# A change to a kernel

A Trainium2 kernel in Tile for eight cores. Each change is traced through the code before it is run; then its result is given, and at the end why.

## The inputs

From the reference program:

~~~python
D_MODEL = 1024
BATCH = 1
SEQ = 512
DEPTH = 2
CHUNK = 64
N_EVEN = (DEPTH + 1) // 2
N_ODD = DEPTH // 2
D_MIX = D_MODEL
D_A = D_MIX // 2
A_HEADS = 8
A_HEAD_DIM = D_A // A_HEADS
A_CONV = 4
LRU_C = 8.0
D_B = D_MIX // 2
B_GROUPS = 8
B_GROUP_DIM = D_B // B_GROUPS
SGU_BLOCK = 128
N_HEADS = 16
HEAD_DIM = D_MODEL // N_HEADS
N_PREV_CHUNKS = 8
BAND = (N_PREV_CHUNKS + 1) * CHUNK
MAX_REL = 256
N_REL = 2 * MAX_REL + 1
D_FF = 2752
FFN_CONV = 3
EPS = 1e-6
NEG_INF = -1e30
kernel_name = "hybrid_rglru_sgu_bandattn_convffn"
~~~

The reference program's inputs, by name, type and shape, before any split over the cores:

~~~text
x: bfloat16 [1, 512, 1024]
norm_ab: bfloat16 [1, 1024]
w_in_ab: bfloat16 [1, 1024, 2048]
lru_conv_w: bfloat16 [1, 4, 512]
lru_conv_b: bfloat16 [1, 512]
lru_gate_r_w: bfloat16 [1, 8, 64, 64]
lru_gate_r_b: bfloat16 [1, 512]
lru_gate_i_w: bfloat16 [1, 8, 64, 64]
lru_gate_i_b: bfloat16 [1, 512]
lru_lambda: bfloat16 [1, 512]
sgu_ln_g: bfloat16 [1, 512]
sgu_ln_b: bfloat16 [1, 512]
sgu_w: bfloat16 [1, 8, 128, 128]
sgu_b: bfloat16 [1, 8, 128]
w_out_ab: bfloat16 [1, 1024, 1024]
norm_attn: bfloat16 [1, 1024]
w_qkv: bfloat16 [1, 1024, 3072]
rel_bias: bfloat16 [1, 16, 513]
w_o: bfloat16 [1, 1024, 1024]
norm_ffn: bfloat16 [2, 1024]
ffn_w_up: bfloat16 [2, 1024, 5504]
ffn_conv_w: bfloat16 [2, 3, 5504]
ffn_conv_b: bfloat16 [2, 5504]
ffn_w_down: bfloat16 [2, 2752, 1024]
norm_final: bfloat16 [1024]
~~~

## The kernel

This version passes the check below. Parts that the changes do not touch are left out, as marked.

~~~python
from concourse import mybir
import concourse.bass as bass
from concourse.masks import make_identity
ALL8 = ("core_a", "core_b", "hbm")
GROUPS = [list(range(8))]
PIECES = [(0, 256), (256, 512)]
T = 512
KT = 8
FF = 344
FFT = [128, 128, 88]
PAD = 4
LRU_C = 8.0
EPS = 1e-6
BF = mybir.dt.bfloat16
F16 = mybir.dt.float16
F32 = mybir.dt.float32
F32R = mybir.dt.float32r
I32 = mybir.dt.int32
AF = mybir.ActivationFunctionType
ALU = mybir.AluOpType
AX = mybir.AxisListType
def input_shard_spec():
    return {
        "lru_conv_w": (None, None, ALL8),
        "lru_conv_b": (None, ALL8),
        "lru_gate_r_w": (None, ALL8, None, None),
        "lru_gate_r_b": (None, ALL8),
        "lru_gate_i_w": (None, ALL8, None, None),
        "lru_gate_i_b": (None, ALL8),
        "lru_lambda": (None, ALL8),
        "sgu_ln_g": (None, ALL8),
        "sgu_ln_b": (None, ALL8),
        "sgu_w": (None, ALL8, None, None),
        "sgu_b": (None, ALL8, None),
        "w_out_ab": (None, None, ALL8),
        "norm_attn": (None, ALL8),
        "rel_bias": (None, ALL8, None),
        "w_o": (None, None, ALL8),
        "norm_ffn": (None, ALL8),
        "ffn_w_down": (None, None, ALL8),
        "norm_final": (ALL8,),
    }
class K:
    def __init__(self, tc, ins, outs):
        self.tc = tc
        self.nc = tc.nc
        self.ins = {k: v[:] for k, v in ins.items()}
        self.out = outs[0]
    def rstd(self, out, ms):
        self.nc.gpsimd.tensor_tensor(out, ms, self.powc[:, 0:1].broadcast_to(list(ms.shape)), ALU.pow)
    def row_diag(self, j, rstd):
        nt = (PIECES[j][1] - PIECES[j][0]) // 128
        dg = self.work.tile([128, nt, 128], F32R, tag="dg", name="dg")
        for t in range(nt):
            self.nc.vector.tensor_scalar(dg[:, t, :], self.ident[:], rstd[:, t : t + 1], None, ALU.mult)
        return dg
    def row_bcast(self, rb, j, dg):
        nc = self.nc
        s, e = PIECES[j]
        n = e - s
        psb = self.ps.tile([128, n], F32, tag="misc", bufs=2, name="psb")
        for t in range(n // 128):
            nc.tensor.matmul(
                psb[:, t * 128 : (t + 1) * 128], lhsT=self.ones_r[:], rhs=dg[:, t, :], start=True, stop=True
            )
        nc.scalar.copy(rb[:, PAD + s : PAD + e], psb[:])
    def load(self):
        nc, ins = self.nc, self.ins
        W = self.wpool
        dma = nc.sync.dma_start
        x = ins["x"][0]
        self.xin = W.tile([128, 4, 1024], BF, name="xin")
        self.w_in = W.tile([128, KT, 256], BF, name="w_in")
        self.w_in16 = W.tile([128, KT, 256], F16, name="w_in16")
        self.w_out = W.tile([128, KT, 128], BF, name="w_out")
        self.w_o = W.tile([128, KT, 128], BF, name="w_o")
        self.w_qkv = W.tile([128, KT, 3, 128], BF, name="w_qkv")
        self.w_up = [W.tile([128, KT, 2, FF], BF, name=f"w_up{l}") for l in range(2)]
        self.w_dn = [W.tile([128, 3, KT, 128], BF, name=f"w_dn{l}") for l in range(2)]
        self.xs = W.tile([128, 4, 128], BF, name="xs")
        self.prA = W.tile([8, 128], BF, name="prA")
        self.prN = W.tile([8, 128], BF, name="prN")
        self.prB = W.tile([52, 128], BF, name="prB")
        self.gates = W.tile([65, 2, 64], BF, name="gates")
        self.sguw = W.tile([128, 128], BF, name="sguw")
        self.bsrow = W.tile([1, 128], BF, name="bsrow")
        self.lnb_b = W.tile([128, 64], BF, name="lnb_b")
        self.relraw = W.tile([2, 513], BF, name="relraw")
        self.reltab = W.tile([2, 640], BF, name="reltab")
        self.relr = W.tile([128, 2, 512], BF, name="relr")
        self.relw = W.tile([128, 2, 512], BF, name="relw")
        prA, prB = self.prA, self.prB
        adma = nc.scalar.dma_start
        nc.vector.memset(prA[:], 0.0)
        nc.vector.memset(prB[:], 0.0)
        for t in range(4):
            adma(out=self.xin[:, t, :], in_=x[t * 128 : (t + 1) * 128, :])
        dma(out=self.prN[:], in_=ins["norm_ab"][0].rearrange("(k p) -> k p", p=128))
        dma(out=prA[0:4, 0:64], in_=ins["lru_conv_w"][0])
        dma(out=prA[4:5, 0:64], in_=ins["lru_conv_b"])
        dma(out=prA[5:6, 0:64], in_=ins["lru_lambda"])
        dma(out=prA[6:7, 64:128], in_=ins["sgu_ln_g"])
        pid = nc.sync.partition_id()
        self.pid = pid
        wi = ins["w_in_ab"][0]
        for g, src in ((3, 3), (0, 0), (1, 2), (2, 1)):
            dma(
                out=self.w_in[:, :, g * 64 : (g + 1) * 64],
                in_=wi[:, bass.ds(pid * 64 + 512 * src, 64)].rearrange("(t p) c -> p t c", p=128),
            )
        g = nc.gpsimd.dma_start
        g(out=self.gates[0:64, 0, :], in_=ins["lru_gate_r_w"][0, 0])
        g(out=self.gates[0:64, 1, :], in_=ins["lru_gate_i_w"][0, 0])
        g(out=self.gates[64:65, 0, :], in_=ins["lru_gate_r_b"])
        g(out=self.gates[64:65, 1, :], in_=ins["lru_gate_i_b"])
        g(out=self.sguw[:], in_=ins["sgu_w"][0, 0])
        g(out=self.bsrow[:], in_=ins["sgu_b"][0])
        g(out=self.lnb_b[:], in_=ins["sgu_ln_b"].broadcast_to([128, 64]))
        dma(
            out=self.xs[:],
            in_=x[:, bass.ds(pid * 128, 128)].rearrange("(t p) c -> p t c", p=128),
        )
        dma(out=prB[48:49, :], in_=ins["norm_attn"])
        dma(out=prB[49:51, :], in_=ins["norm_ffn"])
        dma(out=prB[51:52, :], in_=ins["norm_final"].unsqueeze(0))
        wo = ins["w_out_ab"][0]
        dma(out=self.w_out[0:64, :, :], in_=wo[0:512, :].rearrange("(r p) c -> p r c", p=64))
        dma(out=self.w_out[64:128, :, :], in_=wo[512:1024, :].rearrange("(r p) c -> p r c", p=64))
        cw = ins["ffn_conv_w"].rearrange("l k (g c) -> (l k g) c", g=2)
        cb = ins["ffn_conv_b"].rearrange("l (g c) -> (l g) c", g=2)
        for t in range(3):
            off = pid * FF + t * 128
            dma(out=prB[t * 12 : t * 12 + 12, 0 : FFT[t]], in_=cw[:, bass.ds(off, FFT[t])])
            dma(out=prB[36 + t * 4 : 40 + t * 4, 0 : FFT[t]], in_=cb[:, bass.ds(off, FFT[t])])
        dma(out=self.relraw[:], in_=ins["rel_bias"][0])
        self.load_up(0)
    def load_rel(self):
        nc = self.nc
        nc.gpsimd.tensor_copy(self.reltab[:, 255:639], self.relraw[:, 512:128:-1])
        nc.gpsimd.tensor_copy(self.reltab[:, 0:255], self.relraw[:, 512:513].broadcast_to([2, 255]))
        scr = nc.dram_tensor("rel_scratch", [2, 640], BF)
        nc.sync.dma_start(out=scr[:, 0:639], in_=self.reltab[:, 0:639])
        for h in range(2):
            nc.sync.dma_start(out=self.relr[:, h, :], in_=bass.AP(scr, h * 640, [[1, 128], [1, 512]]))
        self.flip = self.wpool.tile([128, 128], BF, name="flip")
        nc.gpsimd.memset(self.flip[:], 0.0)
        nc.gpsimd.affine_select(
            out=self.flip[:], in_=self.flip[:], compare_op=ALU.not_equal, fill=1.0, base=-127,
            pattern=[[1, 128]], channel_multiplier=1,
        )
    def gated(self, after, **kw):
        d = self.nc.sync.dma_start(**kw)
        if after is not None:
            self.tc.add_manual_dep(
                d.ins, after.ins.name,
                mybir.DependencyInfo(mybir.DependencyClass.Sync, mybir.DependencyReason.DATA),
                reason="keep bulk loads behind the exchange",
            )
    def load_up(self, l, after=None):
        for g in range(2):
            self.gated(
                after,
                out=self.w_up[l][:, :, g, :],
                in_=self.ins["ffn_w_up"][l, :, bass.ds(self.pid * FF + 2752 * g, FF)].rearrange(
                    "(t p) c -> p t c", p=128
                ),
            )
    def load_dn(self, l, after=None):
        wd = self.ins["ffn_w_down"][l].rearrange("(r q) c -> q r c", q=FF)
        for t in range(3):
            self.gated(
                after, out=self.w_dn[l][0 : FFT[t], t, :, :], in_=wd[t * 128 : t * 128 + FFT[t], :, :]
            )
    def load_wo(self, after=None):
        ins = self.ins
        self.gated(after, out=self.w_o[:], in_=ins["w_o"][0].rearrange("(r p) c -> p r c", p=128))
    def load_attn(self, after=None):
        nc, ins = self.nc, self.ins
        for s in range(3):
            self.gated(
                after,
                out=self.w_qkv[:, :, s, :],
                in_=ins["w_qkv"][0, :, bass.ds(self.pid * 128 + 1024 * s, 128)].rearrange(
                    "(t p) c -> p t c", p=128
                ),
            )
    def prep(self):
        nc = self.nc
        W = self.wpool
        self.ident = W.tile([128, 128], BF, name="ident")
        make_identity(nc, self.ident[:])
        self.zw = W.tile([128, 512], BF, name="zw")
        nc.vector.memset(self.zw[:], 0.0)
    def warm(self, count):
        if count:
            ps = self.ps.tile([128, 512], F32, tag="acc", bufs=2, name="pswarm")
            for _ in range(count):
                self.nc.tensor.matmul(ps[:], lhsT=self.zw[:, 0:128], rhs=self.zw[:], start=True, stop=True)
    def prep_more(self):
        nc = self.nc
        W = self.wpool
        self.ident16 = W.tile([128, 128], F16, name="ident16")
        nc.vector.tensor_copy(self.ident16[:], self.ident[:])
        self.powc = W.tile([128, 1], F32, name="powc")
        nc.vector.memset(self.powc[:, 0:1], -0.5)
        self.tiny = W.tile([64, 1], F32, name="tiny")
        nc.vector.memset(self.tiny[:], 1e-30)
        self.ones = W.tile([128, 128], BF, name="ones")
        nc.vector.memset(self.ones[:], 1.0)
        self.mean1 = W.tile([128, 1], BF, name="mean1")
        nc.vector.memset(self.mean1[:], 1.0 / 1024)
        self.ones_r = W.tile([128, 128], F32R, name="ones_r")
        nc.vector.memset(self.ones_r[:].bitcast(F32), 1.0)
        self.xT = W.tile([128, KT, PAD + T], BF, name="xT")
        nc.vector.memset(self.xT[:, :, 0:PAD], 0.0)
        self.rb = [W.tile([128, PAD + T], F32, name=f"rb{i}") for i in range(2)]
        for b in self.rb:
            nc.vector.memset(b[:, 0:PAD], 0.0)
        self.ac = W.tile([65, T], F16, name="ac")
        nc.vector.memset(self.ac[64:65, :], 1.0)
        for st in range(2):
            nc.vector.memset(self.x_recv[st][0][:, :, 0:1], 0.0)
    def prep2(self):
        nc = self.nc
        W = self.wpool
        pst = self.ps.tile([128, 8], BF, tag="misc", bufs=2, name="pstn")
        nc.tensor.transpose(pst[:], self.prN[:], self.ident[0:8, 0:8])
        self.pn = W.tile([128, 8], F32, name="pn")
        nc.vector.tensor_copy(self.pn[:], pst[:])
    def fold(self, c0, c1):
        self.nc.vector.tensor_tensor(
            self.w_in16[:, :, c0:c1], self.w_in[:, :, c0:c1],
            self.pn[:].unsqueeze(2).broadcast_to([128, KT, c1 - c0]), ALU.mult,
        )
    def prep3(self):
        nc = self.nc
        W = self.wpool
        pst = self.ps.tile([128, 8], BF, tag="acc", bufs=2, name="pst")
        nc.tensor.transpose(pst[:], self.prA[:], self.ident[0:8, 0:8])
        self.pa = W.tile([128, 8], F32, name="pa")
        nc.vector.tensor_copy(self.pa[:], pst[:])
        pa = self.pa
        sp = W.tile([64, 8], F32, name="sp")
        lam = pa[0:64, 5:6]
        nc.vector.tensor_scalar(sp[:, 0:1], lam, -1.0, None, ALU.mult)
        nc.vector.tensor_tensor(sp[:, 3:4], lam, sp[:, 0:1], ALU.min)
        nc.vector.tensor_scalar(sp[:, 4:5], sp[:, 0:1], 0.0, None, ALU.max)
        nc.scalar.activation(sp[:, 1:2], sp[:, 3:4], AF.Exp)
        nc.scalar.activation(sp[:, 2:3], sp[:, 1:2], AF.Ln, bias=1.0)
        nc.scalar.preload_act_table_set("gelu_apprx_tanh_and_others")
        nc.vector.tensor_tensor(sp[:, 6:7], sp[:, 4:5], sp[:, 2:3], ALU.add)
        nc.vector.tensor_scalar(sp[:, 5:6], sp[:, 6:7], 0.25 * LRU_C, None, ALU.mult)
        nc.vector.tensor_scalar(sp[:, 7:8], sp[:, 6:7], -0.5 * LRU_C, None, ALU.mult)
        self.sp = sp
    def prep4(self):
        nc = self.nc
        W = self.wpool
        psw = self.ps.tile([128, 128], BF, tag="misc", bufs=2, name="psw")
        nc.tensor.transpose(psw[:], self.sguw[:], self.ident[:])
        self.swT = W.tile([128, 128], BF, name="swT")
        nc.vector.tensor_copy(self.swT[:], psw[:])
        nc.vector.memset(self.swT[64:128, 0:64], 0.0)
        psc = self.ps.tile([128, 128], F32, tag="misc", bufs=2, name="psc")
        nc.tensor.matmul(psc[64:128, :], lhsT=self.lnb_b[:], rhs=self.swT[:], start=True, stop=False)
        nc.tensor.matmul(
            psc[64:128, :], lhsT=self.ones[0:1, 0:64], rhs=self.bsrow[:], start=False, stop=True
        )
        self.sguC = W.tile([128, 128], F32, name="sguC")
        nc.vector.tensor_copy(self.sguC[64:128, :], psc[64:128, :])
    def prep_res(self):
        nc = self.nc
        self.xres = self.wpool.tile([128, T], F32, name="xres")
        psx = self.ps.tile([128, T], BF, tag="misc", bufs=2, name="psx")
        for t in range(4):
            nc.tensor.transpose(psx[:, t * 128 : (t + 1) * 128], self.xs[:, t, :], self.ident[:])
        nc.vector.tensor_copy(self.xres[:], psx[:])
        pst = self.ps.tile([128, 52], BF, tag="misc", bufs=2, name="pstb")
        nc.tensor.transpose(pst[:], self.prB[:], self.ident[0:52, 0:52])
        self.pc = self.wpool.tile([128, 52], F32, name="pc")
        nc.vector.tensor_copy(self.pc[:], pst[:])
        nc.vector.tensor_scalar(self.pc[:, 1:48:2], self.pc[:, 1:48:2], 0.5, None, ALU.mult)
    def prep_bias(self):
        nc = self.nc
        for h in range(2):
            psf = self.ps.tile([128, 512], F32, tag="up", bufs=4, name="psf")
            nc.tensor.matmul(psf[:], lhsT=self.flip[:], rhs=self.relr[:, h, :], start=True, stop=True)
            nc.scalar.activation(self.relw[:, h, :], psf[:], AF.Copy, scale=-1.0)
        nc.gpsimd.memset(self.relw[0:64, :, 448:512], 1e30)
    def first_sq(self, t, eng):
        nc = self.nc
        acc = self.ss0[:, t : t + 1]
        junk = self.work.tile([128, 1024], BF, tag="asb", name="junk")
        if eng == "a":
            nc.scalar.activation(junk[:], self.xin[:, t, :], AF.Square, scale=1.0 / 32, accum_out=acc)
        else:
            nc.vector.tensor_tensor_reduce(
                junk[:], self.xin[:, t, :], self.xin[:, t, :], 1.0 / 1024, 0.0, ALU.mult, ALU.add, acc
            )
    def first_rstd(self, j):
        t0, t1 = PIECES[j][0] // 128, PIECES[j][1] // 128
        ss = self.ss0[:, t0:t1]
        rstd = self.small.tile([128, t1 - t0], F32, tag="fn_r", name="rstd")
        self.nc.vector.tensor_scalar(ss, ss, EPS, None, ALU.add)
        self.rstd(rstd[:], ss)
        return rstd
    def first_T(self, j, tag, bufs):
        nc = self.nc
        s, e = PIECES[j]
        n = e - s
        t0, nt = s // 128, n // 128
        kpb = 1024 // n
        out = []
        for k0 in range(0, KT, kpb):
            pst = self.ps.tile([128, kpb, n], BF, tag=tag, bufs=bufs, name="pstx")
            for t in range(nt):
                for k in range(kpb):
                    nc.tensor.transpose(
                        pst[:, k, t * 128 : (t + 1) * 128],
                        self.xin[:, t0 + t, (k0 + k) * 128 : (k0 + k + 1) * 128],
                        self.ident[:],
                    )
            out.append((self.xT[:, k0 : k0 + kpb, PAD + s : PAD + e], pst))
        return out
    def mixer_mm(self, j, part):
        nc = self.nc
        s, e = PIECES[j]
        n = e - s
        nt = n // 128
        xT = self.xT
        if part == "v":
            ps = self.ps.tile([128, nt, 64], F32, tag="acc", bufs=2, name="psv")
            for t in range(nt):
                for k in range(KT):
                    nc.tensor.matmul(
                        ps[:, t, :],
                        lhsT=xT[:, k, PAD + s + t * 128 : PAD + s + (t + 1) * 128],
                        rhs=self.w_in16[:, k, 192:256],
                        start=k == 0,
                        stop=k == KT - 1,
                    )
        else:
            c0, c1, halo = (0, 128, 3) if part == "z" else (128, 192, 0)
            ps = self.ps.tile([128, n + halo], F32, tag="up", bufs=4, name="psz")
            for k in range(KT):
                nc.tensor.matmul(
                    ps[0 : c1 - c0, :], lhsT=self.w_in16[:, k, c0:c1], rhs=xT[:, k, PAD + s - halo : PAD + e],
                    start=k == 0, stop=k == KT - 1,
                )
        self.mx[j]["ps" + part] = ps
    def mixer_v(self, j, rstd):
        nc = self.nc
        s, e = PIECES[j]
        n = e - s
        nt = n // 128
        st = self.mx[j]
        W = self.work
        gv = W.tile([128, nt, 64], F32, tag="gv", name="gv")
        for t in range(nt):
            nc.scalar.activation(gv[:, t, :], st["psv"][:, t, :], AF.Gelu_apprx_tanh, scale=rstd[:, t : t + 1])
        lnst = self.keep.tile([128, nt, 6], F32, name=f"lnst{j}")
        for t in range(nt):
            nc.vector.bn_stats(lnst[:, t, :], gv[:, t, :])
        trig = self.bcast(self.ln_recv[j][:], lnst[:].rearrange("p t f -> p (t f)"))
        st["gv"] = gv
        return trig
    def mixer_conv(self, j):
        nc = self.nc
        s, e = PIECES[j]
        n = e - s
        st = self.mx[j]
        W = self.work
        rb, pa = self.rb[1], self.pa
        z = W.tile([128, n + 3], F32, tag="mz", name="mz")
        nc.vector.tensor_tensor(z[:], st["psz"][:], rb[:, PAD + s - 3 : PAD + e], ALU.mult)
        c = W.tile([64, n], F32, tag="cva", bufs=1, name="cva")
        nc.vector.tensor_scalar(c[:], z[0:64, 3 : 3 + n], pa[0:64, 3:4], pa[0:64, 4:5], ALU.mult, ALU.add)
        c2 = W.tile([64, n], F32, tag="cvb", bufs=1, name="cvb")
        nc.vector.scalar_tensor_tensor(c2[:], z[0:64, 2 : 2 + n], pa[0:64, 2:3], c[:], ALU.mult, ALU.add)
        c3 = W.tile([64, n], F32, tag="cvc", bufs=1, name="cvc")
        nc.vector.scalar_tensor_tensor(c3[:], z[0:64, 1 : 1 + n], pa[0:64, 1:2], c2[:], ALU.mult, ALU.add)
        ac = self.ac
        nc.vector.scalar_tensor_tensor(ac[0:64, s:e], z[0:64, 0:n], pa[0:64, 0:1], c3[:], ALU.mult, ALU.add)
        st["z"] = z
    def mixer_psr(self, j):
        s, e = PIECES[j]
        psr = self.ps.tile([64, 2, e - s], F32, tag="misc", bufs=2, name="psr")
        for g in range(2):
            self.nc.tensor.matmul(
                psr[:, g, :], lhsT=self.gates[:, g, :], rhs=self.ac[:, s:e], start=True, stop=True
            )
        self.mx[j]["psr"] = psr
    def mixer_gelu(self, j):
        nc = self.nc
        s, e = PIECES[j]
        n = e - s
        st = self.mx[j]
        W = self.work
        z = st["z"]
        zg = W.tile([64, n], F32, tag="mzg", name="mzg")
        nc.vector.tensor_tensor(zg[:], st["psg"][0:64, :], self.rb[1][0:64, PAD + s : PAD + e], ALU.mult)
        ga = W.tile([64, n], F32, tag="ga", name="ga")
        gu = W.tile([128, n], F32, tag="gu", name="gu")
        nc.scalar.activation(gu[64:128, :], z[64:128, 3 : 3 + n], AF.Gelu_apprx_tanh)
        nc.scalar.activation(ga[:], zg[:], AF.Gelu_apprx_tanh)
        st.update(ga=ga, gu=gu)
    def mixer_gates(self, j):
        nc = self.nc
        s, e = PIECES[j]
        n = e - s
        st = self.mx[j]
        W = self.work
        sp = self.sp
        psr = st["psr"]
        th = W.tile([64, 2, n], F32, tag="th", bufs=1, name="th")
        nc.scalar.activation(th[:], psr[:], AF.Tanh, scale=0.5)
        tt = W.tile([64, n], F32, tag="tt", bufs=1, name="tt")
        nc.scalar.activation(tt[:], th[:, 0, :], AF.Tanh, bias=sp[:, 5:6], scale=sp[:, 5:6])
        nc.scalar.preload_act_table_set("natural_log_exp_and_others")
        lg = W.tile([64, n], F32, tag="llg", bufs=1, name="llg")
        nc.scalar.activation(lg[:], tt[:], AF.Ln, bias=self.tiny[:], scale=0.25)
        a = W.tile([64, n], F32, tag="la", bufs=1, name="la")
        nc.scalar.activation(a[:], th[:, 0, :], AF.Exp, bias=sp[:, 7:8], scale=sp[:, 7:8])
        sq = W.tile([64, n], F32, tag="lsq", bufs=1, name="lsq")
        nc.scalar.activation(sq[:], lg[:], AF.Exp, scale=0.5)
        if j < len(PIECES) - 1:
            nc.scalar.preload_act_table_set("gelu_apprx_tanh_and_others")
        else:
            nc.scalar.preload_act_table_set("exp_and_others")
        st.update(th=th, a=a, sq=sq)
    def mixer_ix(self, j):
        nc = self.nc
        s, e = PIECES[j]
        n = e - s
        st = self.mx[j]
        W = self.work
        th = st["th"]
        ix = W.tile([64, n], F32, tag="lix", bufs=1, name="lix")
        nc.vector.scalar_tensor_tensor(ix[:], th[:, 1, :], 1.0, self.ac[0:64, s:e], ALU.add, ALU.mult)
        st["ix"] = ix
    def mixer_scan(self, j):
        nc = self.nc
        s, e = PIECES[j]
        n = e - s
        st = self.mx[j]
        W = self.work
        a, sq, ix = st["a"], st["sq"], st["ix"]
        ia = W.tile([64, n], F32, tag="lia", bufs=1, name="lia")
        nc.vector.scalar_tensor_tensor(ia[:], a[:], 1.0, ix[:], ALU.add, ALU.mult)
        u = W.tile([64, n], F32, tag="lu", bufs=1, name="lu")
        nc.vector.tensor_tensor(u[:], ia[:], sq[:], ALU.mult)
        self.mixer_vn(j)
        h = self.hs
        init = 0.0 if s == 0 else h[:, s - 1 : s]
        nc.vector.tensor_tensor_scan(h[:, s:e], a[:], u[:], init, ALU.mult, ALU.add)
        y = self.ypay[j]
        nc.vector.tensor_tensor(y[0:64, :], h[:, s:e], st["ga"][:], ALU.mult)
    def mixer_sgu(self, j):
        nc = self.nc
        s, e = PIECES[j]
        n = e - s
        nt = n // 128
        W = self.work
        st = self.mx[j]
        mv = self.small.tile([128, nt, 2], F32, tag="mv", name="mv")
        rv = self.ln_recv[j][:].rearrange("p r (t f) -> p r t f", f=6)
        for t in range(nt):
            self.arrived = nc.vector.bn_aggr(mv[:, t, :], rv[:, :, t, :])
        rstd = self.small.tile([128, nt], F32, tag="lnr", name="lnr")
        nc.vector.tensor_scalar(rstd[:], mv[:, :, 1], EPS, None, ALU.add)
        self.rstd(rstd[:], rstd[:])
        st["ln"] = mv, rstd
    def mixer_vn(self, j):
        nc = self.nc
        s, e = PIECES[j]
        nt = (e - s) // 128
        st = self.mx[j]
        mv, rstd = st["ln"]
        vn = self.work.tile([128, nt, 64], F16, tag="vn", name="vn")
        for t in range(nt):
            nc.vector.tensor_scalar(
                vn[:, t, :], st["gv"][:, t, :], mv[:, t, 0:1], rstd[:, t : t + 1], ALU.subtract, ALU.mult
            )
        st["vn"] = vn
    def mixer_sgu_out(self, j):
        nc = self.nc
        s, e = PIECES[j]
        n = e - s
        nt = n // 128
        W = self.work
        st = self.mx[j]
        vn = st["vn"]
        psm = self.ps.tile([128, n], F32, tag="misc", bufs=2, name="psm")
        for t in range(nt):
            nc.tensor.matmul(
                psm[64:128, t * 128 : (t + 1) * 128], lhsT=vn[:, t, :], rhs=self.swT[:], start=True, stop=True
            )
        y = self.ypay[j]
        m = W.tile([128, n], F32, tag="sgm", name="sgm")
        nc.vector.scalar_tensor_tensor(
            m[64:128, :].rearrange("p (t i) -> p t i", i=128),
            psm[64:128, :].rearrange("p (t i) -> p t i", i=128),
            self.pa[64:128, 6:7],
            self.sguC[64:128, :].unsqueeze(1).broadcast_to([64, nt, 128]),
            ALU.mult,
            ALU.add,
        )
        nc.vector.tensor_tensor(y[64:128, :], m[64:128, :], st["gu"][64:128, :], ALU.mult)
        self.bcast(self.y_recv[j][:], y)
    def sem(self):
        self.nsem += 1
        return self.cc.sems[self.nsem - 1]
    def bcast(self, recv, src):
        sem = self.sem()
        self.cc.remote_dma_broadcast_einops(
            recv, src[:], remote_sem=sem, repeat="R p f -> S p R f"
        )
        trig = self.nc.cur_bb.bb.instructions[-1]
        self.cc.wait_inc(sem, 16, acquire=[recv])
        return trig
    def proj_out(self, j, recv, w):
        nc = self.nc
        s, e = PIECES[j]
        ps = self.ps.tile([128, e - s], F32, tag="acc", bufs=2, name="pso")
        for r in range(8):
            nc.tensor.matmul(ps[:], lhsT=w[:, r, :], rhs=recv[:, r, :], start=r == 0, stop=r == 7)
        return ps
    def resid(self, j, ps, stage, gcol):
        nc = self.nc
        s, e = PIECES[j]
        n = e - s
        xr = self.xres[:, s:e]
        nc.vector.tensor_tensor(xr, xr, ps[:], ALU.add)
        g = self.pc[:, gcol : gcol + 1]
        sq = self.work.tile([128, n], BF, tag="sq", name="sq")
        nc.scalar.activation(sq[:], xr, AF.Square)
        pay = self.xpay[stage][j]
        if stage < 3:
            nc.vector.tensor_scalar(pay[:, 0 : n // 2].bitcast(BF), xr, g, None, ALU.mult)
            return sq, None
        xg = self.work.tile([128, n], BF, tag="xgf", name="xgf")
        nc.vector.tensor_scalar(xg[:], xr, g, None, ALU.mult)
        return sq, xg
    def send_x(self, j, stage, sqxg):
        nc = self.nc
        sq, xg = sqxg
        s, e = PIECES[j]
        n = e - s
        nt = n // 128
        pay = self.xpay[stage][j]
        pss = self.ps.tile([128, nt], F32, tag="misc", bufs=2, name="pss")
        for t in range(nt):
            nc.tensor.matmul(
                pss[:, t : t + 1], lhsT=sq[:, t * 128 : (t + 1) * 128], rhs=self.mean1[:],
                start=True, stop=True,
            )
        if xg is not None:
            pst = self.ps.tile([128, n], BF, tag="misc", bufs=2, name="pstf")
            for t in range(nt):
                nc.tensor.transpose(
                    pst[:, t * 128 : (t + 1) * 128], xg[:, t * 128 : (t + 1) * 128], self.ident[:]
                )
            nc.scalar.copy(pay[:, 0 : n // 2].bitcast(BF), pst[:])
        nc.vector.tensor_scalar(pay[:, n // 2 : n // 2 + nt], pss[:], EPS / 8, None, ALU.add)
        return self.bcast(self.x_recv[stage][j][:, :, 1:], pay)
    def norm_stats(self, j, stage):
# ... lines 566 to 570 left out
        ss = self.small.tile([128, nt], F32, tag="nss", name="nss")
# ... lines 572 to 574 left out
        rstd = self.small.tile([128, nt], F32, tag="nrs", name="nrs")
        self.rstd(rstd[:], ss[:])
        return rstd
    def norm_in(self, j, stage):
        recv = self.x_recv[stage][j]
        rstd = self.norm_stats(j, stage)
        if j > 0 and stage != 1:
            m = (PIECES[j - 1][1] - PIECES[j - 1][0]) // 2
            self.nc.vector.tensor_copy(recv[:, :, 0:1], self.x_recv[stage][j - 1][:, :, m : m + 1])
        return rstd
    def ffn_up(self, l, stage, pending, bulk=None):
        nc = self.nc
        rb = self.rb[stage % 2]
        W = self.work
        items = [(j, t, g) for j in range(len(PIECES)) for t in range(3) for g in range(2)]
        st = {}
        trig = {}
        def col(t, g, i):
            m = FFT[t]
            c = t * 12 + (3 * l + i) * 2 + g if i < 3 else 36 + t * 4 + 2 * l + g
            return self.pc[0:m, c : c + 1]
        def mm(i):
# ... lines 597 to 599 left out
            ps = self.ps.tile([128, n + 2], F32, tag="up", bufs=4, name="psup")
# ... lines 601 to 609 left out
        def scale(i):
# ... lines 611 to 615 left out
            z = W.tile([128, n + 2], F16, tag="fz", bufs=4, name="fz")
            nc.vector.tensor_tensor(z[0:m, :], ps[0:m, :], rb[0:m, PAD + s - 2 : PAD + e], ALU.mult)
            a = W.tile([128, n], F16, tag="fa", name="fa")
            nc.scalar.activation(
                a[0:m, :], z[0:m, 2 : 2 + n], AF.Identity, bias=col(t, g, 3), scale=col(t, g, 2)
            )
            b = W.tile([128, n], F16, tag="fb", bufs=4, name="fb")
            nc.scalar.activation(b[0:m, :], z[0:m, 1 : 1 + n], AF.Copy, scale=col(t, g, 1))
            st["z", i] = (z, a, b, n)
        def tap(i):
            _, t, g = items[i]
            m = FFT[t]
            z, a, b, n = st["z", i]
            c0 = W.tile([128, n], F16, tag="fc0", bufs=3, name="fc0")
            nc.vector.scalar_tensor_tensor(
                c0[0:m, :], z[0:m, 0:n], col(t, g, 0), a[0:m, :], ALU.mult, ALU.add
            )
            st["c0", i] = c0
        def add(i):
# ... lines 635 to 638 left out
            c = W.tile([128, n], F16, tag=f"fd{g}", bufs=3, name="fd")
# ... lines 640 to 642 left out
            if g == 0:
                th = W.tile([128, n], F32, tag="fth", name="fth")
                nc.scalar.activation(th[0:m, :], c[0:m, :], AF.Tanh, scale=0.5)
                st["th", i] = th
        def gate(i):
            _, t, g = items[i]
            m = FFT[t]
            th, gt = st.pop(("th", i)), st.pop(("c", i))
            sg = W.tile([128, 256], F16, tag="fsg", name="fsg")
            nc.vector.scalar_tensor_tensor(sg[0:m, :], th[0:m, :], 1.0, gt[0:m, :], ALU.add, ALU.mult)
            st["sg", i] = sg
        def hidden(i):
            j, t, g = items[i]
            m = FFT[t]
            sg, ut = st.pop(("sg", i)), st.pop(("c", i + 1))
            h = self.hpay[l][j][t]
            eng = nc.gpsimd if i < len(items) - 2 else nc.vector
            eng.tensor_tensor(h[:], sg[0:m, :], ut[0:m, :], ALU.mult)
            trig[j, t] = self.bcast(self.h_recv[l][j][t][:], h)
        n = len(items)
        r0 = self.norm_in(0, stage)
        r1 = dg = None
        for i in range(n + 2):
            if i < n:
                if i == 6:
                    self.row_bcast(rb, 1, dg)
                if i == 0:
                    pending[0]()
                mm(i)
                if i == 0:
                    self.row_bcast(rb, 0, self.row_diag(0, r0))
                if i == 1:
                    pending[1]()
                scale(i)
                if i == 0:
                    continue
            late = i >= n
            if i - 1 < n:
                tap(i - 1)
            if not late and i % 2 == 1 and i >= 3:
                gate(i - 3)
            if i - 1 < n:
                add(i - 1)
            if not late and i % 2 == 1 and i >= 3:
                hidden(i - 3)
            if late and i == n + 1:
                gate(n - 2)
                hidden(n - 2)
            if i == 2:
                r1 = self.norm_in(1, stage)
                if bulk is not None:
                    bulk(self.arrived)
            if i == 3:
                dg = self.row_diag(1, r1)
        return trig
    def ffn_down(self, j, l, mid=None):
        nc = self.nc
        s, e = PIECES[j]
        n = e - s
        ps = self.ps.tile([128, n], F32, tag="acc", bufs=2, name="psd")
        for t in range(3):
            m = FFT[t]
            recv = self.h_recv[l][j][t]
            for r in range(8):
                nc.tensor.matmul(
                    ps[:], lhsT=self.w_dn[l][0:m, t, r, :], rhs=recv[:, r, :],
                    start=(t == 0 and r == 0), stop=(t == 2 and r == 7),
                )
            if t == 0 and mid is not None:
                mid()
        return ps
    def qk_mm(self, j, stage, mid=None):
        nc = self.nc
        n = PIECES[j][1] - PIECES[j][0]
        xg = self.x_recv[stage][j]
        pq = []
        for i in range(2):
            ps = self.ps.tile([128, n], F32, tag="acc", bufs=2, name="psqk")
            for k in range(KT):
                nc.tensor.matmul(
                    ps[:], lhsT=self.w_qkv[:, k, i, :], rhs=xg[:, k, 1 : 1 + n // 2].bitcast(BF),
                    start=k == 0, stop=k == KT - 1,
                )
            pq.append(ps)
            if i == 0 and mid is not None:
                mid()
        return pq
    def qk_scale(self, j, stage, pq):
        nc = self.nc
        s, e = PIECES[j]
        rb = self.rb[stage % 2][:, PAD + s : PAD + e]
        nc.vector.scalar_tensor_tensor(self.qT[:, s:e], pq[0][:], -0.125, rb, ALU.mult, ALU.mult)
        nc.vector.tensor_tensor(self.kT[:, s:e], pq[1][:], rb, ALU.mult)
    def v_mm(self, j, stage, rstd):
        nc = self.nc
        s, e = PIECES[j]
        xg = self.x_recv[stage][j]
        for t in range(s // 128, e // 128):
            ps = self.ps.tile([128, 128], F32, tag="up", bufs=4, name="psv2")
            tt = t - s // 128
            for k in range(KT):
                nc.tensor.matmul(
                    ps[:], lhsT=xg[:, k, 1 + tt * 64 : 1 + (tt + 1) * 64].bitcast(BF), rhs=self.w_qkv[:, k, 2, :],
                    start=k == 0, stop=k == KT - 1,
                )
            nc.scalar.activation(self.vt[:, t, :], ps[:], AF.Copy, scale=rstd[:, tt : tt + 1])
    def attn_scores(self, qt):
        nc = self.nc
        W = self.work
        w = (qt + 1) * 128
        mx = self.small.tile([128, 6], F32, tag="amx", bufs=4, name="amx")
        p = W.tile([128, 2, w], F16, tag=f"ap{qt}", bufs=1, name="ap")
        for h in range(2):
            hp = slice(h * 64, (h + 1) * 64)
            pss = self.ps.tile([128, w], F32, tag="up", bufs=4, name="pssc")
            nc.tensor.matmul(
                pss[:], lhsT=self.qT[hp, qt * 128 : (qt + 1) * 128], rhs=self.kT[hp, 0:w],
                start=True, stop=True,
            )
            sb = W.tile([128, 512], F32, tag="asb", name="asb")
            nc.vector.tensor_tensor_reduce(
                sb[:, 0:w], pss[:], self.relw[:, h, 512 - w : 512], 1.0, 3.0e38, ALU.add, ALU.min,
                mx[:, h : h + 1],
            )
            nc.scalar.activation(
                p[:, h, :], sb[:, 0:w], AF.Exp, bias=mx[:, h : h + 1], scale=-1.0,
                accum_out=mx[:, 2 + h : 3 + h],
            )
        return p, mx
    def attn_norm(self, pm):
        p, mx = pm
        self.nc.vector.reciprocal(mx[:, 4:6], mx[:, 2:4])
        for h in range(2):
            self.nc.vector.tensor_scalar(p[:, h, :], p[:, h, :], mx[:, 4 + h : 5 + h], None, ALU.mult)
    def attn_T(self, qt, pm):
        nc = self.nc
        p, _ = pm
        w = (qt + 1) * 128
        out = []
        for h in range(2):
            pst = self.ps.tile([128, w], F16, tag="misc", bufs=2, name="pstp")
            for b in range(qt + 1):
                nc.tensor.transpose(
                    pst[:, b * 128 : (b + 1) * 128], p[:, h, b * 128 : (b + 1) * 128], self.ident16[:]
                )
            pt = self.work.tile([128, 512], F16, tag="apt", bufs=4, name="apt")
            if h == 0:
                nc.scalar.copy(pt[:, 0:w], pst[:])
            else:
                nc.vector.tensor_copy(pt[:, 0:w], pst[:])
            out.append(pt)
        return out
    def attn_pv(self, qt, pts):
        nc = self.nc
        pso = self.ps.tile([128, 128], F32, tag="acc", bufs=2, name="psov")
        for h in range(2):
            hp = slice(h * 64, (h + 1) * 64)
            for b in range(qt + 1):
                nc.tensor.matmul(
                    pso[hp, :], lhsT=self.vt[:, b, hp], rhs=pts[h][:, b * 128 : (b + 1) * 128],
                    start=b == 0, stop=b == qt,
                )
        j = next(j for j, (s, e) in enumerate(PIECES) if s <= qt * 128 < e)
        s, e = PIECES[j]
        nc.vector.tensor_copy(self.opay[j][:, qt * 128 - s : (qt + 1) * 128 - s], pso[:])
        if (qt + 1) * 128 == e:
            self.bcast(self.o_recv[j][:], self.opay[j])
    def final(self, j):
        nc = self.nc
        s, e = PIECES[j]
        n = e - s
        nt = n // 128
        recv = self.x_recv[3][j]
        rstd = self.norm_stats(j, 3)
        for t in range(nt):
            fo = self.work.tile([128, 8, 128], BF, tag="asb", name="fo")
            nc.vector.tensor_scalar(
                fo[:], recv[:, :, 1 + t * 64 : 1 + (t + 1) * 64].bitcast(BF), rstd[:, t : t + 1], None, ALU.mult
# ... lines 821 to 824 left out
    def build(self):
        tc, nc = self.tc, self.nc
        NP = len(PIECES)
# ... lines 828 to 835 left out
        ):
            kp = self.keep
            ln = [e - s for s, e in PIECES]
            self.ln_recv = [kp.tile([128, 8, ln[j] // 128 * 6], F32, name=f"lnr{j}") for j in range(NP)]
            self.ypay = [kp.tile([128, ln[j]], F16, name=f"yp{j}") for j in range(NP)]
            self.y_recv = [kp.tile([128, 8, ln[j]], F16, name=f"yr{j}") for j in range(NP)]
            xw = [n // 2 + n // 128 for n in ln]
            self.xpay = [[kp.tile([128, xw[j]], F32, name=f"xp{st}_{j}") for j in range(NP)] for st in range(4)]
            xr = [[kp.tile([128, 8, 1 + xw[j]], F32, name=f"xr{st}_{j}") for j in range(NP)] for st in range(2)]
            self.x_recv = [xr[0], xr[1], xr[0], xr[1]]
            self.hpay = [[[kp.tile([FFT[t], ln[j]], F16, name=f"hp{l}_{j}_{t}") for t in range(3)] for j in range(NP)] for l in range(2)]
            hr = [[kp.tile([FFT[t], 8, ln[j]], F16, name=f"hr{j}_{t}") for t in range(3)] for j in range(NP)]
            self.h_recv = [hr, hr]
            self.opay = [kp.tile([128, ln[j]], F16, name=f"op{j}") for j in range(NP)]
            self.o_recv = self.y_recv
            self.qT = kp.tile([128, T], F16, name="qT")
            self.kT = kp.tile([128, T], F16, name="kT")
            self.vt = kp.tile([128, 4, 128], F16, name="vt")
            self.hs = kp.tile([64, T], F32, name="hs")
            shared = [*self.ln_recv, *self.y_recv]
            shared = [t[:] for t in shared]
            for st in range(2):
                shared += [t[:, :, 1:] for t in self.x_recv[st]]
            for j in range(NP):
                shared += [t[:] for t in hr[j]]
            nsem = (1 + 1 + 4 + 6 + 1) * NP
            with tc.collective(replica_groups=GROUPS, shared_outs=shared, sems=nsem) as self.cc:
                E = mybir.EngineType
                with tc.manual_schedule(engines={E.PE, E.Activation, E.DVE, E.Pool}):
                    self.body()
    def body(self):
        nc = self.nc
        self.ss0 = self.wpool.tile([128, 4], F32, name="ss0")
        nc.scalar.preload_act_table_set("natural_log_exp_and_others")
        self.prep()
        self.load()
        self.prep_more()
        self.warm(6)
        self.prep2()
        TA = self.first_T(0, "misc", 2)
        self.first_sq(0, "a")
        self.first_sq(1, "v")
        r0 = self.first_rstd(0)
        nc.vector.tensor_copy(*[v[:] for v in TA[0]])
        nc.vector.tensor_copy(*[v[:] for v in TA[1]])
        self.fold(192, 256)
        self.first_sq(2, "a")
        self.first_sq(3, "a")
        TB = self.first_T(1, "up", 4)
        nc.scalar.copy(*[v[:] for v in TB[0]])
        nc.vector.tensor_copy(*[v[:] for v in TB[1]])
        self.prep3()
        dg0 = self.row_diag(0, r0)
        self.mixer_mm(0, "v")
        self.row_bcast(self.rb[1], 0, dg0)
        self.fold(0, 64)
        self.fold(64, 128)
        self.mixer_v(0, r0)
        r1 = self.first_rstd(1)
        self.load_rel()
        self.fold(128, 192)
        self.mixer_mm(0, "z")
        self.mixer_conv(0)
        self.mixer_mm(0, "g")
        self.mixer_gelu(0)
        self.mixer_mm(1, "v")
        self.row_bcast(self.rb[1], 1, self.row_diag(1, r1))
        self.mixer_v(1, r1)
        self.mixer_mm(1, "z")
        self.mixer_psr(0)
        self.mixer_conv(1)
        self.mixer_gates(0)
        self.mixer_mm(1, "g")
        self.mixer_ix(0)
        self.mixer_gelu(1)
        self.mixer_psr(1)
        self.prep4()
        self.mixer_sgu(0)
        self.mixer_scan(0)
        self.mixer_sgu_out(0)
        self.mixer_gates(1)
        self.mixer_sgu(1)
        self.load_dn(0, self.arrived)
        self.mixer_ix(1)
        self.mixer_scan(1)
        self.mixer_sgu_out(1)
        self.prep_res()
        ps = self.proj_out(0, self.y_recv[0], self.w_out)
        self.send_x(0, 0, self.resid(0, ps, 0, 49))
        self.prep_bias()
        sx = self.ffn(0, 0, 48, self.late_proj(self.y_recv[1], self.w_out, 0, 49), self.load_attn)
        self.attn_all(sx)
        sx = self.ffn(1, 2, 51, self.late_proj(self.o_recv[1], self.w_o, 2, 50), lambda a: self.load_dn(1, a))
        sx()
        for j in range(2):
            self.final(j)
    def late_proj(self, recv, w, stage, gcol):
        box = []
        def project():
            ps = self.proj_out(1, recv, w)
            box.append(self.resid(1, ps, stage, gcol))
        return project, lambda: self.send_x(1, stage, box[0])
    def attn_all(self, send_prev):
        rb = self.rb[1]
        dg0 = self.row_diag(0, self.nr0)
        pq = self.qk_mm(0, 1, send_prev)
        self.row_bcast(rb, 0, dg0)
        self.qk_scale(0, 1, pq)
        self.v_mm(0, 1, self.nr0)
        r1 = self.norm_in(1, 1)
        self.load_wo(self.arrived)
        self.load_up(1, self.arrived)
        p0 = self.attn_scores(0)
        dg1 = self.row_diag(1, r1)
        p1 = self.attn_scores(1)
        self.attn_norm(p0)
        pq = self.qk_mm(1, 1)
        self.row_bcast(rb, 1, dg1)
        t0 = self.attn_T(0, p0)
        self.attn_norm(p1)
        t1 = self.attn_T(1, p1)
        self.v_mm(1, 1, r1)
        self.qk_scale(1, 1, pq)
        self.attn_pv(0, t0)
        p2 = self.attn_scores(2)
        self.attn_pv(1, t1)
        p3 = self.attn_scores(3)
        self.attn_norm(p2)
        t2 = self.attn_T(2, p2)
        self.attn_norm(p3)
        self.attn_pv(2, t2)
        t3 = self.attn_T(3, p3)
        ps = self.proj_out(0, self.o_recv[0], self.w_o)
        sx = self.resid(0, ps, 2, 50)
        self.attn_pv(3, t3)
        self.send_x(0, 2, sx)
    def ffn(self, l, stage, gcol, pending, bulk=None):
        self.ffn_up(l, stage, pending, bulk)
        ps0 = self.ffn_down(0, l)
        sx = self.resid(0, ps0, stage + 1, gcol)
        ps1 = self.ffn_down(1, l, lambda: self.send_x(0, stage + 1, sx))
        if stage + 1 < 3:
            self.nr0 = self.norm_in(0, stage + 1)
        sx1 = self.resid(1, ps1, stage + 1, gcol)
        return lambda: self.send_x(1, stage + 1, sx1)
def kernel(tc, ins, outs):
    K(tc, ins, outs).build()
~~~

## The check

Each version is built for the chip and then run in the instruction-level simulator with its race detector on. The run must end, and the outputs must be finite and agree with the reference within bounds. A version can fail by a data race, a semaphore race, a deadlock, NaN or inf, wrong values, a read of memory that it has not written, or a refusal by the build. The simulator fills memory that was never written with NaN and refuses most reads of bytes that still belong to an earlier tile. Tile gives a tile its slot at its first write; tiles of one tag take their slots in the order in which the code first writes them, while other ready work may be reordered; a deadlock over slots is found when the kernel is built. The race detector takes semaphore waits and drains, with what follows from them, as order. Queue order serves between TensorE's matmuls and transposes, except in the row-tile case below; on another engine it does not order a compute instruction's write after an earlier compute instruction's read, whatever the distance. It also counts as data races, when nothing orders them, two engines on one PSUM bank and 32-partition quadrant, reads included; two matmuls from different row tiles of one tiling mode into one bank and quadrant; and two Pool instructions in which different Q7 cores both read or both write the same 16 partitions, the cores being counted from each operand's start partition. A wait on an engine's compute instruction covers its earlier compute instructions. Most reads of SBUF or PSUM bytes last written under another tensor's name are refused, padding included.

## Change 1, to the kernel above

~~~diff
--- before.py
+++ after.py
@@ -54,11 +54,11 @@
         for t in range(nt):
             self.nc.vector.tensor_scalar(dg[:, t, :], self.ident[:], rstd[:, t : t + 1], None, ALU.mult)
         return dg
-    def row_bcast(self, rb, j, dg):
-        nc = self.nc
-        s, e = PIECES[j]
-        n = e - s
-        psb = self.ps.tile([128, n], F32, tag="misc", bufs=2, name="psb")
+    def row_bcast(self, rb, j, dg, tag="misc", bufs=2):
+        nc = self.nc
+        s, e = PIECES[j]
+        n = e - s
+        psb = self.ps.tile([128, n], F32, tag=tag, bufs=bufs, name="psb")
         for t in range(n // 128):
             nc.tensor.matmul(
                 psb[:, t * 128 : (t + 1) * 128], lhsT=self.ones_r[:], rhs=dg[:, t, :], start=True, stop=True
@@ -93,13 +93,9 @@
         adma = nc.scalar.dma_start
         nc.vector.memset(prA[:], 0.0)
         nc.vector.memset(prB[:], 0.0)
-        for t in range(4):
+        for t in range(2):
             adma(out=self.xin[:, t, :], in_=x[t * 128 : (t + 1) * 128, :])
         dma(out=self.prN[:], in_=ins["norm_ab"][0].rearrange("(k p) -> k p", p=128))
-        dma(out=prA[0:4, 0:64], in_=ins["lru_conv_w"][0])
-        dma(out=prA[4:5, 0:64], in_=ins["lru_conv_b"])
-        dma(out=prA[5:6, 0:64], in_=ins["lru_lambda"])
-        dma(out=prA[6:7, 64:128], in_=ins["sgu_ln_g"])
         pid = nc.sync.partition_id()
         self.pid = pid
         wi = ins["w_in_ab"][0]
@@ -108,6 +104,12 @@
                 out=self.w_in[:, :, g * 64 : (g + 1) * 64],
                 in_=wi[:, bass.ds(pid * 64 + 512 * src, 64)].rearrange("(t p) c -> p t c", p=128),
             )
+        adma(out=prA[0:4, 0:64], in_=ins["lru_conv_w"][0])
+        adma(out=prA[4:5, 0:64], in_=ins["lru_conv_b"])
+        adma(out=prA[5:6, 0:64], in_=ins["lru_lambda"])
+        adma(out=prA[6:7, 64:128], in_=ins["sgu_ln_g"])
+        for t in range(2, 4):
+            dma(out=self.xin[:, t, :], in_=x[t * 128 : (t + 1) * 128, :])
         g = nc.gpsimd.dma_start
         g(out=self.gates[0:64, 0, :], in_=ins["lru_gate_r_w"][0, 0])
         g(out=self.gates[0:64, 1, :], in_=ins["lru_gate_i_w"][0, 0])
@@ -248,10 +250,12 @@
         nc.scalar.activation(sp[:, 1:2], sp[:, 3:4], AF.Exp)
         nc.scalar.activation(sp[:, 2:3], sp[:, 1:2], AF.Ln, bias=1.0)
         nc.scalar.preload_act_table_set("gelu_apprx_tanh_and_others")
+        self.sp = sp
+    def prep3_tail(self):
+        nc, sp = self.nc, self.sp
         nc.vector.tensor_tensor(sp[:, 6:7], sp[:, 4:5], sp[:, 2:3], ALU.add)
         nc.vector.tensor_scalar(sp[:, 5:6], sp[:, 6:7], 0.25 * LRU_C, None, ALU.mult)
         nc.vector.tensor_scalar(sp[:, 7:8], sp[:, 6:7], -0.5 * LRU_C, None, ALU.mult)
-        self.sp = sp
     def prep4(self):
         nc = self.nc
         W = self.wpool
@@ -270,11 +274,11 @@
     def prep_res(self):
         nc = self.nc
         self.xres = self.wpool.tile([128, T], F32, name="xres")
-        psx = self.ps.tile([128, T], BF, tag="misc", bufs=2, name="psx")
+        psx = self.ps.tile([128, T], BF, tag="acc", bufs=2, name="psx")
         for t in range(4):
             nc.tensor.transpose(psx[:, t * 128 : (t + 1) * 128], self.xs[:, t, :], self.ident[:])
         nc.vector.tensor_copy(self.xres[:], psx[:])
-        pst = self.ps.tile([128, 52], BF, tag="misc", bufs=2, name="pstb")
+        pst = self.ps.tile([128, 52], BF, tag="acc", bufs=2, name="pstb")
         nc.tensor.transpose(pst[:], self.prB[:], self.ident[0:52, 0:52])
         self.pc = self.wpool.tile([128, 52], F32, name="pc")
         nc.vector.tensor_copy(self.pc[:], pst[:])
@@ -715,15 +719,13 @@
         nc = self.nc
         n = PIECES[j][1] - PIECES[j][0]
         xg = self.x_recv[stage][j]
-        pq = []
+        pq = self.ps.tile([128, 2, n], F32, tag="acc", bufs=2, name="psqk")
         for i in range(2):
-            ps = self.ps.tile([128, n], F32, tag="acc", bufs=2, name="psqk")
             for k in range(KT):
                 nc.tensor.matmul(
-                    ps[:], lhsT=self.w_qkv[:, k, i, :], rhs=xg[:, k, 1 : 1 + n // 2].bitcast(BF),
+                    pq[:, i, :], lhsT=self.w_qkv[:, k, i, :], rhs=xg[:, k, 1 : 1 + n // 2].bitcast(BF),
                     start=k == 0, stop=k == KT - 1,
                 )
-            pq.append(ps)
             if i == 0 and mid is not None:
                 mid()
         return pq
@@ -731,8 +733,8 @@
         nc = self.nc
         s, e = PIECES[j]
         rb = self.rb[stage % 2][:, PAD + s : PAD + e]
-        nc.vector.scalar_tensor_tensor(self.qT[:, s:e], pq[0][:], -0.125, rb, ALU.mult, ALU.mult)
-        nc.vector.tensor_tensor(self.kT[:, s:e], pq[1][:], rb, ALU.mult)
+        nc.vector.scalar_tensor_tensor(self.qT[:, s:e], pq[:, 0, :], -0.125, rb, ALU.mult, ALU.mult)
+        nc.vector.tensor_tensor(self.kT[:, s:e], pq[:, 1, :], rb, ALU.mult)
     def v_mm(self, j, stage, rstd):
         nc = self.nc
         s, e = PIECES[j]
@@ -774,8 +776,10 @@
         self.nc.vector.reciprocal(mx[:, 4:6], mx[:, 2:4])
         for h in range(2):
             self.nc.vector.tensor_scalar(p[:, h, :], p[:, h, :], mx[:, 4 + h : 5 + h], None, ALU.mult)
-    def attn_T(self, qt, pm):
-        nc = self.nc
+    def attn_T(self, qt, pm, mid=None):
+        nc = self.nc
+        if mid is not None:
+            mid()
         p, _ = pm
         w = (qt + 1) * 128
         out = []
@@ -881,28 +885,29 @@
         self.fold(192, 256)
         self.first_sq(2, "a")
         self.first_sq(3, "a")
-        TB = self.first_T(1, "up", 4)
-        nc.scalar.copy(*[v[:] for v in TB[0]])
-        nc.vector.tensor_copy(*[v[:] for v in TB[1]])
-        self.prep3()
         dg0 = self.row_diag(0, r0)
         self.mixer_mm(0, "v")
         self.row_bcast(self.rb[1], 0, dg0)
         self.fold(0, 64)
         self.fold(64, 128)
+        self.prep3()
         self.mixer_v(0, r0)
+        self.mixer_mm(0, "z")
+        self.fold(128, 192)
+        TB = self.first_T(1, "up", 4)
+        self.mixer_conv(0)
+        self.prep3_tail()
+        nc.scalar.copy(*[v[:] for v in TB[0]])
+        nc.vector.tensor_copy(*[v[:] for v in TB[1]])
         r1 = self.first_rstd(1)
-        self.load_rel()
-        self.fold(128, 192)
-        self.mixer_mm(0, "z")
-        self.mixer_conv(0)
         self.mixer_mm(0, "g")
         self.mixer_gelu(0)
+        self.mixer_psr(0)
+        self.load_rel()
         self.mixer_mm(1, "v")
         self.row_bcast(self.rb[1], 1, self.row_diag(1, r1))
         self.mixer_v(1, r1)
         self.mixer_mm(1, "z")
-        self.mixer_psr(0)
         self.mixer_conv(1)
         self.mixer_gates(0)
         self.mixer_mm(1, "g")
@@ -913,13 +918,13 @@
         self.mixer_sgu(0)
         self.mixer_scan(0)
         self.mixer_sgu_out(0)
+        self.prep_res()
         self.mixer_gates(1)
         self.mixer_sgu(1)
         self.load_dn(0, self.arrived)
         self.mixer_ix(1)
         self.mixer_scan(1)
         self.mixer_sgu_out(1)
-        self.prep_res()
         ps = self.proj_out(0, self.y_recv[0], self.w_out)
         self.send_x(0, 0, self.resid(0, ps, 0, 49))
         self.prep_bias()
@@ -938,8 +943,10 @@
     def attn_all(self, send_prev):
         rb = self.rb[1]
         dg0 = self.row_diag(0, self.nr0)
-        pq = self.qk_mm(0, 1, send_prev)
-        self.row_bcast(rb, 0, dg0)
+        def mid():
+            self.row_bcast(rb, 0, dg0)
+            send_prev()
+        pq = self.qk_mm(0, 1, mid)
         self.qk_scale(0, 1, pq)
         self.v_mm(0, 1, self.nr0)
         r1 = self.norm_in(1, 1)
@@ -950,25 +957,24 @@
         p1 = self.attn_scores(1)
         self.attn_norm(p0)
         pq = self.qk_mm(1, 1)
-        self.row_bcast(rb, 1, dg1)
-        t0 = self.attn_T(0, p0)
-        self.attn_norm(p1)
+        self.row_bcast(rb, 1, dg1, "up", 4)
+        t0 = self.attn_T(0, p0, lambda: self.attn_norm(p1))
         t1 = self.attn_T(1, p1)
+        self.attn_pv(0, t0)
+        self.attn_pv(1, t1)
+        self.qk_scale(1, 1, pq)
         self.v_mm(1, 1, r1)
-        self.qk_scale(1, 1, pq)
-        self.attn_pv(0, t0)
         p2 = self.attn_scores(2)
-        self.attn_pv(1, t1)
         p3 = self.attn_scores(3)
+        ps = self.proj_out(0, self.o_recv[0], self.w_o)
         self.attn_norm(p2)
+        sx = self.resid(0, ps, 2, 50)
         t2 = self.attn_T(2, p2)
         self.attn_norm(p3)
+        self.send_x(0, 2, sx)
         self.attn_pv(2, t2)
         t3 = self.attn_T(3, p3)
-        ps = self.proj_out(0, self.o_recv[0], self.w_o)
-        sx = self.resid(0, ps, 2, 50)
         self.attn_pv(3, t3)
-        self.send_x(0, 2, sx)
     def ffn(self, l, stage, gcol, pending, bulk=None):
         self.ffn_up(l, stage, pending, bulk)
         ps0 = self.ffn_down(0, l)
~~~

### Trace

**Step 1. Hunks in order.**
- `row_bcast` gains `tag`/`bufs`; `psb` may live in "misc" or "up".
- `load`: xin tiles 2 and 3 go to the sync queue; four `prA` loads go to the Activation queue, after `xin[0:2]`.
- `prep3` is split: three DVE ops on `sp` columns 5 to 7 move to `prep3_tail`.
- `prep_res`: `psx` and `pstb` go from "misc" to "acc".
- `qk_mm`: two PSUM tiles become one `pq` [128, 2, 256] F32 in "acc"; `qk_scale` follows.
- `attn_T` gets a `mid` called first.
- `body`: `prep3`, `first_T(1)`, z of piece 0, `mixer_psr(0)`, `load_rel` and `prep_res` move.
- `attn_all`: `row_bcast` inside `mid`, the second one in "up"; `attn_pv`, `qk_scale(1)`, `proj_out(0)`, `resid` and `send_x(0, 2)` move.

**Step 2. prA.** Does anything read `prA` before its loads? The memset of the whole tile is written first, then the four DMAs, then `nc.tensor.transpose(pst[:], self.prA[:], ...)` in `prep3`. Tile tracks the write-after-write and read-after-write across the new queue. For the data of `prA`, the Activation queue waits only for an early DVE memset, which needs nothing from Activation. Plain SBUF loads from Activation are legal. xin 2 and 3 are read by `first_sq(2)`, `first_sq(3)` and `first_T(1)`, which follow `load()`. Closed.

**Step 3. sp and pa.** First readers of `pa`: `mixer_conv(0)`, after `prep3`. First readers of `sp` 5 and 7: `mixer_gates(0)`, after `prep3_tail`. The tail reads column 2 (Ln output) and column 4, both written in `prep3`, and `self.sp = sp` now precedes the tail. Activation tables: body start preloads the log/exp set; Square and copy come next, then Exp and Ln, then the gelu preload, then the gelu of `mixer_v(0)`. The set is right at each call.

**Step 4. Folds and xT.** `mixer_mm(0, "z")` reads `w_in16` columns 0:128, folded by `fold(0, 64)` and `fold(64, 128)` before it. `fold(128, 192)` comes before `mixer_mm(0, "g")`. Its rhs is `xT` columns 1 to 260 with s=0: pad columns plus piece 0, written by the two TA copies. Piece 1 is first read in `mixer_mm(1, "v")`, after both TB copies. `mixer_conv(0)` reads `rb[1]` columns 1 to 260, pad memset plus `row_bcast(0)`. `first_rstd(1)` follows `first_sq(2)` and `(3)`. Nothing unwritten is read.

**Step 5. "acc", two slots.** Does a new tile need a slot whose last reader stands later? pswarm is finished on PE; psv0 and `pst` fill both slots. `pst` is read by the `pa` copy, psv0 by `mixer_v(0)`, both before psv1. psv1 is read by `mixer_v(1)`, before `psx`; `psx` and `pstb` are each copied out inside `prep_res`, before `proj_out(0)`. At most two are live, with releases earlier in the code. Closed.

**Step 6. "misc", two slots.** psr0 is now live from `mixer_psr(0)` to the Tanh in `mixer_gates(0)`. psb1 takes the other slot and is released by its scalar copy. psr1 comes after `mixer_gates(0)`, so there is room. Then psr1 stays live until `mixer_gates(1)`, while psw, psc and psm(0) pass through the remaining slot. If slots rotated strictly, psc would need psr1's slot, with its reader later. Tile allocates from a free pool, and the order psr0, psb1 versus psb1, psr0 leaves one free slot either way: psw is copied to `swT` before psc, and psc to `sguC` before psm. Moving `psx` to "acc" is what lets `prep_res` stand before `mixer_gates(1)` without contending there.

**Step 7. "up", four slots.** psz0, TB0, TB1, psg0: four, and psz0 is already consumed by `mixer_conv(0)` before psg0. psz1 follows the consumption of psg0 by `mixer_gelu(0)`. Each TB tile is 4·256·2 = 2048 bytes, one bank. In attention, psb in "up" is copied at once by Activation; psv2 and pssc are each read immediately after their matmuls. Row tiles: pssc with h=0 and h=1 are separate tiles, and slot reuse passes through the DVE read. Closed.

**Step 8. One bank for two groups.** `pq` uses 2·256·4 = 2048 bytes, exactly one bank. Group i=0 runs k=0..7 and ends. Then i=1, k=0 carries `start`, clearing bits of the whole bank. Does this damage group 0? The Trainium skill's PSUM page says `first_mm` clears bits and not data, and group 0 receives no further accumulating matmul. Columns are disjoint. Between the groups `mid` writes psb and pss in "misc" only. No engine reads `pq` until `qk_scale`, after i=1. Each DVE op there has one PSUM input and `rb` from SBUF. Values are unchanged.

**Step 9. Attention slots.** At `attn_pv(0)`, "acc" holds pq(1) and takes psov; the DVE copy to `opay` frees it, and `attn_pv(1)` uses it again. `qk_scale(1)` frees pq. `proj_out(0)` takes one, released by `resid` before `attn_pv(2)`. "apt" has four: t0 and t1 fill it, both consumed by `attn_pv(0)` and `(1)` before t2. "amx" has four for p0..p3. `row_bcast(1)` no longer enters "misc", and pss in `send_x(0, 2)` comes after t2's copies.

**Step 10. Attention data.** `attn_pv(1)` reads `vt` blocks 0 and 1, written by `v_mm(0)`. `attn_scores(2)` reads `qT` 256:384 and `kT` 0:384; `qk_scale(1)` now precedes it, after `row_bcast(1)`. `v_mm(1)` writes blocks 2 and 3 before `attn_pv(2)`. The `mid` of `attn_T(0)` normalises p1 before `attn_T(1)`. p2 and p3 are normalised before their transposes. Closed by code order.

**Step 11. Exchange order.** `send_x(0, 2)` now precedes the broadcast of `opay[1]`. Each broadcast takes its own entry of `sems`, in the same order on all cores, with the same total; counts cannot mix.
Can `x_recv[2][0]`, which is `xr[0][0]`, be overwritten while a peer still reads stage 0? The payload follows `proj_out(0, o_recv[0])`, which waits for every peer's `opay[0]`. A peer sends that after `attn_pv(1)`, behind its PE and DVE work on `ffn_up(0)` and `norm_in(1, 0)`. For `o_recv[0]`, stored in `y_recv[0]`, peers read it in `proj_out` before their stage 0 send, which was received. The later `h_recv` reuse follows `x(0, 2)` from peers, past their `ffn_down(1, 0)` in PE order. Ordered.
Could PE stall? `proj_out(0)` waits for broadcasts that every core issued at `attn_pv(1)`, needing nothing later. In `mid`, `send_prev` still precedes `norm_in(1, 1)`.

**Step 12. Pool and left-out lines.** `load_rel` runs later on Pool, with operands starting at partition 0, and still before `prep_bias` reads `relr` and `flip`. The work pool's default depth and `norm_stats` are in left-out lines; the longer life of `sq` adds no second live tile before `send_x(0, 2)`.

**Step 13. Weighing.** No fault followed from any step. The riskiest new access is the shared `pq` bank, closed by `start=k == 0` only after group 0 has stopped; next is the earlier `send_x(0, 2)`, closed by the `o_recv[0]` wait. The forecast is that the version passes.

Verdict before the run: it passes the check (chance of passing: 89 in 100).

### Result

The version passed the check.

## Why change 1 passed

A near version deadlocked:

~~~text
concourse.bass_interp.DeadlockException: Deadlock detected!
Tile psov_1118 (needed by I-1119, InstMatmult from kernel.py::807) is waiting for a slot of tag 'acc' of pool 'ps' (bufs=2); all of that tag's slots are held by psqk_1075, psqk_1084.
If the tiles on a line above must be live at the same time, raise bufs= for their tag or give some of them another tag.
Core 0, ins I-1120, InstMatmult from kernel.py::807 deadlocked waiting for instruction I-1119, InstMatmult from kernel.py::807 to start in instruction I-1120
Core 0, ins I-1121, InstTensorCopy from kernel.py::813 deadlocked waiting for instruction I-1120, InstMatmult from kernel.py::807 to complete in instruction I-1121
[cut]
~~~

From that version to this one:

~~~diff
--- before.py
+++ after.py
@@ -720,13 +720,11 @@
         n = PIECES[j][1] - PIECES[j][0]
         xg = self.x_recv[stage][j]
-        pq = []
+        pq = self.ps.tile([128, 2, n], F32, tag="acc", bufs=2, name="psqk")
         for i in range(2):
-            ps = self.ps.tile([128, n], F32, tag="acc", bufs=2, name="psqk")
             for k in range(KT):
                 nc.tensor.matmul(
-                    ps[:], lhsT=self.w_qkv[:, k, i, :], rhs=xg[:, k, 1 : 1 + n // 2].bitcast(BF),
+                    pq[:, i, :], lhsT=self.w_qkv[:, k, i, :], rhs=xg[:, k, 1 : 1 + n // 2].bitcast(BF),
                     start=k == 0, stop=k == KT - 1,
                 )
-            pq.append(ps)
             if i == 0 and mid is not None:
                 mid()
@@ -736,6 +734,6 @@
         s, e = PIECES[j]
         rb = self.rb[stage % 2][:, PAD + s : PAD + e]
-        nc.vector.scalar_tensor_tensor(self.qT[:, s:e], pq[0][:], -0.125, rb, ALU.mult, ALU.mult)
-        nc.vector.tensor_tensor(self.kT[:, s:e], pq[1][:], rb, ALU.mult)
+        nc.vector.scalar_tensor_tensor(self.qT[:, s:e], pq[:, 0, :], -0.125, rb, ALU.mult, ALU.mult)
+        nc.vector.tensor_tensor(self.kT[:, s:e], pq[:, 1, :], rb, ALU.mult)
     def v_mm(self, j, stage, rstd):
         nc = self.nc
~~~

The tightest place is tag `acc` (`bufs=2`) in `attn_all`. The change puts `self.attn_pv(0, t0)` and `self.attn_pv(1, t1)` ahead of `self.qk_scale(1, 1, pq)`, so the q and k sums of piece 1 are still unread when `psov` needs a slot.

In the near version `qk_mm` took two `acc` tiles. The message names them as holders, psqk_1075 and psqk_1084, with psov_1118 waiting, I-1120 behind I-1119 and the `InstTensorCopy` I-1121 behind I-1120. That copy is the `opay` write. The DVE reads that would free both psqk tiles stand after it in `qk_scale`, and `manual_schedule` lists PE and DVE; the shown part of the message stops before them, so this last link is likely.

Here `pq = self.ps.tile([128, 2, n], F32, tag="acc", ...)` holds both sums in one slot: 2·256·4 = 2048 bytes, one bank. The second slot serves `psov`, freed by each `opay` copy. The second group's `start` clears bits, not data (PSUM skill page), and the first group has already stopped.

The original kernel had two psqk tiles too, but ran `qk_scale(1, 1, pq)` before `attn_pv(0, t0)`.

The deciding rule, that a tile waits for a free slot of its tag, comes from the message.

On a chip. No chip run of this version is shown, and a pass in the simulator leaves that open.

The trace in hindsight. The forecast was right. Step 9 decided it: "acc" holds pq(1) and takes psov, and the copy to `opay` frees that slot for `attn_pv(1)`. Step 8 closes the price of sharing one bank: group 0 has ended before group 1 starts, and its data stays. No step that the verdict rests on proves false; Step 3 slips only in naming `mixer_conv(0)` as the first reader of `pa`, since `prep3` itself reads it first, through `lam`, after the copy that writes it. Step 13 names the shared bank as the riskiest access and leaves out the slot count, though Step 9 had counted it. Step 12 rested on left-out lines for the work pool's depth and `norm_stats`; the pass settles those doubts for the simulator. The earlier `send_x(0, 2)` of Step 11 also passed the check.

To carry over. When reads that free PSUM tiles are moved behind later work drawing on the same tag, count the slots still held at that point in the fixed engine order. If two finished sums are merged into one bank, check that the first has stopped before the second group's `start`.
